# A change to a kernel

A Trainium2 kernel in raw Bass. Each change is traced through the code before it is run; then its result is given, and at the end why.

## The inputs

From the reference program:

~~~python
D_MODEL = 1024
BATCH = 1
SEQ = 1024
DEPTH = 1
DEC_BATCH = 8
DEC_SEQ = 16
PAST_LEN = 512
CHUNK = 64
RMS_EPS = 1e-6
L2_EPS = 1e-6
A_HEADS = 8
A_HEAD_DIM = 64
A_WIDTH = A_HEADS * A_HEAD_DIM
A_PREV_CHUNKS = 8
A_REACH = A_PREV_CHUNKS * CHUNK
A_BAND = A_REACH + CHUNK
MAX_REL = 128
B_HEADS = 4
B_DK = 128
B_DV = 128
B_KW = B_HEADS * B_DK
B_VW = B_HEADS * B_DV
B_CONV_CH = 2 * B_KW + B_VW
CONV_WIDTH = 4
D_FF = 4 * D_MODEL
IN_SPLIT_SIZES = (A_WIDTH, A_WIDTH, A_WIDTH, B_CONV_CH, B_VW, B_HEADS, B_HEADS, D_MODEL, D_MODEL)
IN_COLS = sum(IN_SPLIT_SIZES)
kernel_name = "hybrid_chunkband_attn_gated_deltanet_step"
_drawn_inputs = setup_inputs
def setup_inputs(seed: int = 0) -> dict:
    key = jax.random.key(seed)
    ks = jax.random.split(key, 24)
    f32 = jnp.float32
    cache_len = min(A_REACH, PAST_LEN)
    def nrm(k, shape, scale):
        return jax.random.normal(k, shape, f32) * scale
    def gain(k, shape):
        return 1.0 + 0.02 * jax.random.normal(k, shape, f32)
    return {
        'x_prompt': nrm(ks[0], (BATCH, SEQ, D_MODEL), 1.0),
        'x_sample': nrm(ks[1], (DEC_BATCH, DEC_SEQ, D_MODEL), 1.0),
        'cache_attn_k': nrm(ks[2], (DEPTH, DEC_BATCH, cache_len, A_HEADS, A_HEAD_DIM), 1.0),
        'cache_attn_v': nrm(ks[3], (DEPTH, DEC_BATCH, cache_len, A_HEADS, A_HEAD_DIM), 1.0),
        'state_conv': nrm(ks[4], (DEPTH, DEC_BATCH, CONV_WIDTH - 1, B_CONV_CH), 1.0),
        'state_delta': nrm(ks[5], (DEPTH, DEC_BATCH, B_HEADS, B_DK, B_DV), B_DK ** -0.5),
        'norm_mix_pre': gain(ks[6], (DEPTH, D_MODEL)),
        'w_in': nrm(ks[7], (DEPTH, D_MODEL, IN_COLS), D_MODEL ** -0.5),
        'rel_bias': nrm(ks[8], (DEPTH, A_HEADS, 2 * MAX_REL + 1), 0.2),
        'conv_w': nrm(ks[9], (DEPTH, CONV_WIDTH, B_CONV_CH), CONV_WIDTH ** -0.5),
        'a_log': jnp.log(jax.random.uniform(ks[10], (DEPTH, B_HEADS), f32, 1.0, 16.0)),
        'dt_bias': nrm(ks[11], (DEPTH, B_HEADS), 0.1),
        'delta_norm_w': gain(ks[12], (DEPTH, B_DV)),
        'w_proj_a': nrm(ks[13], (DEPTH, A_WIDTH, D_MODEL), A_WIDTH ** -0.5),
        'w_proj_b': nrm(ks[14], (DEPTH, B_VW, D_MODEL), B_VW ** -0.5),
        'w_out': nrm(ks[15], (DEPTH, D_MODEL, D_MODEL), D_MODEL ** -0.5),
        'norm_mix_post': gain(ks[16], (DEPTH, D_MODEL)),
        'norm_mlp_pre': gain(ks[17], (DEPTH, D_MODEL)),
        'w_up': nrm(ks[18], (DEPTH, D_MODEL, D_FF), D_MODEL ** -0.5),
        'w_down': nrm(ks[19], (DEPTH, D_FF, D_MODEL), D_FF ** -0.5),
        'norm_mlp_post': gain(ks[20], (DEPTH, D_MODEL)),
    }
def setup_inputs(seed=0):
    import zlib
    import numpy as np
    out = dict(_drawn_inputs(seed))
    spreads = {}
    factors = {'dt_bias': 3.915,
     'delta_norm_w': 37.28,
     'norm_mix_post': 10.265,
     'norm_mlp_pre': 37.399,
     'norm_mlp_post': 64.425,
     'rel_bias': 6.114,
     'cache_attn_k': 3.377}
    for name, (base, spread) in spreads.items():
        noise = np.random.default_rng([zlib.crc32(name.encode()), seed]).standard_normal(out[name].shape)
        drawn = base * np.exp(spread * noise) if base else spread * noise
        out[name] = __import__('jax').numpy.asarray(drawn.astype(out[name].dtype))
    for name, factor in factors.items():
        out[name] = (out[name] * factor).astype(out[name].dtype)
    return out
~~~

## The kernel

This version passes the check below. Parts that the changes do not touch are left out, as marked.

~~~python
import math
from contextlib import ExitStack
import concourse.bass as bass
from concourse import mybir
ALU = mybir.AluOpType
ACT = mybir.ActivationFunctionType
AX = mybir.AxisListType
F32 = mybir.dt.float32
F32R = mybir.dt.float32r
P = 128
D = 1024
DC = D // P
TP = 1024
NB, TS = 8, 16
T = TP + NB * TS
NT = T // P
NPT = TP // P
TG, NTG = 384, T // 384
AH, AD = 8, 64
AW = AH * AD
REACH = 512
NR = 128
HB, DK = 4, 128
CW = 4
CONV = 3 * HB * DK
CC = CONV // P
FF = 4 * D
EPS = 1e-6
NEG = -1.0e30
COL_Z = 3 * AW + CONV
COL_AB = COL_Z + HB * DK
COL_GATE = COL_AB + 2 * HB
# ... lines 33 to 38 stand in the diff
    shape = list(a.shape)
    shape[at] = n
# ... lines 41 to 43 left out
def sems(env, tag, *names):
    made = [env.nc.alloc_semaphore(name=f"{tag}_{n}") for n in names]
    env.sems += made
    return made
# ... lines 48 to 50 left out
    env.sems = []
def weight_pipe(env, tag, memory):
    w = Env()
    w.raw, w.hi, w.lo = memory
    w.landed = sems(env, tag, *[f"w_landed{i}" for i in range(WRING)])
    w.hi_made, w.lo_made, w.prod = sems(env, tag, "w_hi_made", "w_lo_made", "prod")
    return w
def slab_memory(env, tag, c):
    return [[c.enter_context(env.nc.sbuf_tensor(f"{tag}_{kind}{i}", [P, DC, P], dt)) for i in range(WRING)]
            for kind, dt in (("w_raw", F32), ("w_hi", F32R), ("w_lo", F32R))]
def load_slab(sp, w, i, s, src):
    sp.wait_ge(w.lo_made, 2 * i + s + 1)
    sp.dma_start(w.raw[s][:, :, :], src).then_inc(w.landed[s], 16)
def split_hi(act, w, i, s, last=None):
    act.wait_ge(w.landed[s], 16 * i + 16)
    act.wait_ge(*(last or (w.prod, NTG * (2 * i + s + 1))))
    act.activation(w.hi[s][:, :, :], w.raw[s][:, :, :], ACT.Copy).then_inc(w.hi_made, 1)
def split_lo(pool, w, i, s):
# ... lines 69 to 80 stand in the diff
    return pool.affine_select(out=out, in_=out, compare_op=op, fill=fill, base=base,
                              pattern=pattern, channel_multiplier=cm)
def stage_norm_in(env):
    nc, I = env.nc, env.inp
    squared, rooted, inv, diag_made, turned, gained, hi_made, lo_even, lo_odd, const, st_turned, st_copied, vec, gain_in = sems(
        env, "n", "squared", "rooted", "inv", "diag_made", "turned", "gained", "hi_made", "lo_even", "lo_odd",
        "const", "st_turned", "st_copied", "vec", "gain_in")
    xl = sems(env, "n", *[f"x_landed{t}" for t in range(NT)])
    wab_clear, = sems(env, "n", "wab_clear")
    RING, HRING = 4, 6
    with ExitStack() as c:
# ... lines 92 to 98 left out
        st = c.enter_context(nc.sbuf_tensor("n_state", [NB * (CW - 1), CONV], F32))
        own = [c.enter_context(nc.psum_tensor(f"n_ps{i}", [P, 512], F32)) for i in range(2)]
        banks = [own[0], own[1], env.ps[NTG - 1], env.ps[2 * NTG - 1]]
        ps = [bank[:, :].rearrange("p (k t) -> p k t", t=P) for bank in banks]
# ... lines 103 to 108 left out
        w = env.w_in_pipe
        w_in = I["w_in"].rearrange("l (c p) n -> p (l c) n", p=P)
# ... lines 111 to 117 stand in the diff
        def gain(dve, g):
            dve.wait_ge(turned, g + 1)
# ... lines 120 to 198 left out
        def _(pool):
# ... lines 200 to 215 left out
            pool.sem_inc(w.lo_made, WRING)
# ... lines 217 to 219 left out
                    split_lo(pool, w, 0, SLAB_AT.index(t + 1))
        @block.tensor
# ... lines 222 to 236 stand in the diff
                pe.wait_ge(diag_made, t + 1)
                for g in (2 * t, 2 * t + 1):
# ... lines 239 to 258 left out
def stage_in_proj(env):
    nc, I = env.nc, env.inp
    with ExitStack() as c:
        w = env.w_in_pipe
        free, out_s0, out_s1, ab_made, conv_in, conv_y, conv_c, silued, tail, halo = sems(
            env, "i", "free", "sent0", "sent1", "ab_made", "conv_in", "conv_y", "conv_c", "silued", "tail", "halo")
        ab_rows, ab_read, gated, gact = sems(env, "i", "ab_rows", "ab_rows_read", "gates_dve", "gates_act")
        sent = (out_s0, out_s1)
        env.proj_sent = [(sem, 16 * (sum(NSLAB) // 2) + 16) for sem in sent]
        prod = w.prod
# ... lines 269 to 275 left out
        st = [staged(f"i_out{i}", [P, T]) for i in range(2)]
# ... lines 277 to 279 left out
        ps = env.ps
# ... lines 281 to 287 left out
        block = c.enter_context(nc.Block())
        NA, NZ = 3 * AW // P, COL_Z // P
# ... lines 290 to 296 stand in the diff
                for s in range(2):
                    load_slab(sp, w, i, s, w_in[:, :, bass.ds((2 * i + s) * P, P)])
            for s in range(2):
                sp.wait_ge(sent[s], 16 * (NA // 2) + 16)
            for dst, row, sem in ((env.v, 2 * AW, env.v_in), (env.q, 0, env.qk_in), (env.k, AW, env.qk_in)):
# ... lines 302 to 312 left out
        def store(act, i, s):
            act.dma_start(env.proj[bass.ds((2 * i + s) * P, P), :], st[s][:, :]).then_inc(sent[s], 16)
        @block.scalar
        def _(act):
            for s in range(2):
                split_hi(act, w, 1, s)
                act.wait_ge(free, 3 * s + 3 + CREDIT)
                act.dma_start(env.proj[s * P:(s + 1) * P, :], st[s][:, :]).then_inc(sent[s], 16)
# ... lines 321 to 324 left out
            act.activation(sp_e[:, :, :], sp_e[:, :, :], ACT.Exp, scale=-1.0).then_inc(gact, 1)
            act.wait_ge(gact, 3)
# ... lines 327 to 332 stand in the diff
                        split_hi(act, w, i + 1, s)
                        evacuated(i, s)
                        store(act, i, s)
# ... lines 336 to 345 left out
            with act.Fori(NZ // 2, NZ // 2 + 2) as i:
                for s in range(2):
                    split_hi(act, w, i + 1, s)
                    evacuated(i, s)
                    act.wait_ge(sent[s], 16 * i + 16)
# ... lines 351 to 360 stand in the diff
        def _(dve):
            dve.sem_inc(free, CREDIT)
            for s in range(2):
                dve.sem_inc(sent[s], 16)
# ... lines 365 to 377 left out
            for x in range(2):
                part = slice(64 * x, 64 * x + 64)
# ... lines 380 to 390 left out
            step(dve.scalar_tensor_tensor(out=sp_e[:, :, :], in0=sp_m[:, :, :], scalar=2.0, in1=at_[:, :, :],
                                          op0=ALU.mult, op1=ALU.subtract))
            dve.wait_ge(gact, 4)
# ... lines 394 to 409 stand in the diff
                    n = 2 * i + s - NA
                    cc = n
# ... lines 412 to 453 left out
            with dve.Fori(NZ // 2, NZ // 2 + 2) as i:
                for s in range(2):
                    dve.wait_ge(silued, 2 * i + s - NA + 1)
# ... lines 457 to 463 stand in the diff
            for g in range(NTG):
# ... lines 465 to 473 stand in the diff
                first = TP + 64 * n if n < 2 else 64 * (n - 2)
                for x in range(2):
# ... lines 476 to 490 stand in the diff
    KEYS = 5 * P
    STEP = AH + 1
    NU = NPT * STEP
# ... lines 494 to 502 stand in the diff
        env, "a", "ext_made", "pre_made", "pre_read_act", "pre_read_dve", "bias_made", "saved")
    s_made, s_read, s_part, p_made, p_scaled = sems(
        env, "a", "s_made", "s_read", "s_part", "p_made", "p_scaled")
    tr_made, tr_read, av_made, av_read, r_made, qd_made, tk_made, tk_read = sems(
        env, "a", "tr_made", "tr_read", "av_made", "av_read", "r_made", "qd_made", "tk_made", "tk_read")
    with ExitStack() as c:
        def sb(name, shape):
            return c.enter_context(nc.sbuf_tensor("a_" + name, shape, F32))
        q, k, v = env.q, env.k, env.v
        vt = sb("v_tok", [P, NT, AW])
        k_out = nc.alloc_sbuf_tensor_at("a_k_out", [P, NT - NPT // 2, AW], F32, offset=env.ob_at)
        tail_out = nc.alloc_sbuf_tensor_at("a_tail_out", [ROWS, CONV], F32,
                                           offset=env.ob_at + 4 * (NT - NPT // 2) * AW)
        bias = sb("bias", [P, AH, KEYS])
        FAR = KEYS - 2 * P
        bias_s = sb("bias_s", [P, REACH + TS])
        bias_own = sb("bias_own", [P, 2 * P - TS])
        rb = sb("rb", [AH, 2 * NR + 1])
        spare = env.ob_at + 4 * (NT - NPT // 2) * AW + 4 * CONV
# ... lines 522 to 531 stand in the diff
            f"a_s{i}", [P, KEYS], F32, offset=late + 4 * KEYS * (i - 3)) for i in range(SR)]
        assert late + 8 * KEYS + 8 * P <= env.c_at + 16 * T
        nmax, rsum, rinv = sb("nmax", [P, SR]), sb("rsum", [P, SR]), sb("rinv", [P, SR])
        part = sb("part", [P, 1])
# ... lines 536 to 551 stand in the diff
            return b * STEP + AH
        def keys_of(u):
# ... lines 554 to 559 stand in the diff
            return keys_of(u)[2] if prompt(u) else 5
        def tiles(u):
            return sum(1 + (blocks(n) > 4) for n in range(u))
        def group(u):
            return 5 * (u // STEP) + u % STEP // 2
# ... lines 565 to 572 left out
        STEPS = NU + 8
        side = {j: n for n, j in enumerate(j for st in range(STEPS) for j in side_jobs(st))}
        @block.sync
        def _(sp):
            sp.dma_start(rb[:, :], I["rel_bias"].rearrange("l h r -> (l h) r")).then_inc(rb_in, 16)
            sp.wait_ge(ext_made, 2)
            sp.dma_start(scratch, ext[:, :]).then_inc(ext_out, 16)
# ... lines 580 to 599 stand in the diff
            for name, src in (("k", k_out[:, 0:half, :]), ("v", vt[:, half:NPT, :])):
                sp.dma_start(O_[f"prompt_{name}"].rearrange("l a (t p) h d -> p (l a t) (h d)", p=P),
                             src).then_inc(saved, 16)
            for name, src in (("k", k_out[:, half, :]), ("v", vt[:, NPT, :])):
                sp.dma_start(O_[f"sample_{name}"].rearrange("l b t h d -> (l b t) (h d)"),
                             src).then_inc(saved, 16)
            sp.dma_start(O_["prompt_conv"].rearrange("l a w c -> (l a w) c"),
# ... lines 607 to 619 stand in the diff
            done = 0
            def step(ins):
# ... lines 622 to 624 left out
                pool.wait_ge(picked, done)
# ... lines 626 to 653 left out
            for x in range(2):
                part = slice(64 * x, 64 * x + 64)
# ... lines 656 to 664 left out
            step(pool.tensor_copy(bias[:, :, 0:FAR], bc(bias[:, :, FAR], 2, FAR)))
            pool.memset(bias[64:P, :, 0:64], NEG).then_inc(far_made, 1)
# ... lines 667 to 672 stand in the diff
            bank = banks[n % 4]
            if kind == "v":
# ... lines 675 to 683 left out
        def _(act):
            for n in range(0, NPRE, 2):
                pre_read(act, n, lambda d, x: act.activation(d, x, ACT.Copy), pre_a)
            def turned(u):
                act.wait_ge(tr_made, tiles(u) + 1)
                if u == AH + 2:
                    act.wait_ge(saved, 16 * 6)
                if u >= 4:
                    act.wait_ge(av_made, group(u - 4) + 1)
                n = min(blocks(u), 4) * P
                act.activation(turned_p(u)[:, 0:n], TR[:, 0:n], ACT.Copy).then_inc(tr_read, 1)
# ... lines 695 to 700 stand in the diff
                if kind == "X":
                    stood = TK[:, 0:P].rearrange("p (j w q) -> p j w q", w=2, q=TS)
                    act.activation(env.oa[0:64, :, TP + TS * x:TP + TS * (x + 1)], stood[0:64, :, 0, :], ACT.Copy)
                    act.activation(env.oa[64:P, :, TP + TS * x:TP + TS * (x + 1)], stood[64:P, :, 1, :], ACT.Copy
# ... lines 705 to 713 stand in the diff
                if st < NU:
                    n = keys_of(st)[2] * P if prompt(st) else KEYS
                    act.wait_ge(s_read, st + 1)
                    if st >= SR:
                        act.wait_ge(r_made, st - SR + 1)
                    x = s[st % SR][:, 0:n]
                    act.activation(x, x, ACT.Exp, scale=-1.0, bias=nmax[:, st % SR:st % SR + 1],
# ... lines 721 to 726 stand in the diff
            dve.tensor_scalar(ext[:, 0:2 * P], rb[:, 1:2 * NR + 1], 1.0 / SC, None, ALU.mult).then_inc(ext_made, 1)
            dve.tensor_scalar(ext[:, 2 * P:3 * P], rb[:, 2 * NR:2 * NR + 1].to_broadcast([AH, P]), 1.0 / SC, None, ALU.mult
                              ).then_inc(ext_made, 1)
            for i in range(2):
                dve.memset(qd[i][:, :, :], 0.0).then_inc(qd_made, 1)
            dve.memset(bias_own[:, :], NEG).then_inc(bias_made, 1)
# ... lines 733 to 736 left out
            dve.memset(bias[0:64, :, KEYS - 64:], NEG).then_inc(bias_made, 1)
            dve.wait_ge(bias_made, 2)
# ... lines 739 to 745 stand in the diff
                    dve.wait_ge(p_made, u - SR + 1)
                least = nmax[:, r:r + 1]
                if prompt(u):
                    b, h, n, _ = keys_of(u)
# ... lines 750 to 769 stand in the diff
                dve.wait_ge(p_made, u + 1)
# ... lines 771 to 776 left out
            def out(u):
                dve.wait_ge(av_made, group(u) + 1)
                if prompt(u):
# ... lines 780 to 783 left out
                    dve.tensor_copy(env.oa[:, h // 2, b * P:(b + 1) * P], O[:, 0:P]).then_inc(av_read, 1)
                else:
# ... lines 786 to 791 stand in the diff
                    if prompt(st):
                        soft(st + 1)
                if st + 1 < NU and not prompt(st + 1):
# ... lines 795 to 797 left out
                    if b >= 2:
                        dve.wait_ge(s_made, stream(b - 2) + 1)
# ... lines 800 to 805 left out
                if 0 <= u < NU and (u % STEP % 2 or not prompt(u)):
                    out(u)
# ... lines 808 to 813 stand in the diff
                if n >= 4:
# ... lines 815 to 834 left out
            def scores_pair(u):
# ... lines 836 to 859 stand in the diff
                if u:
# ... lines 861 to 869 left out
            def side_turn(j):
                kind, x = j
                if side[j]:
                    pe.wait_ge(tk_read, side[j])
                if kind == "X":
                    pe.wait_ge(av_read, group(stream(x)) + 1)
# ... lines 876 to 884 stand in the diff
                pe.wait_ge(tr_read, tiles(u + 2))
                if u:
                    pe.wait_ge(av_read, group(u))
                b, h, n, k0 = keys_of(u)
# ... lines 889 to 893 left out
                last.then_inc(av_made, 1)
            def values_stream(u):
# ... lines 896 to 917 stand in the diff
                        values_stream(u)
                    elif u % STEP % 2:
# ... lines 920 to 922 left out
def stage_delta(env):
    nc, I, O_ = env.nc, env.inp, env.out
# ... lines 925 to 936 left out
    STEPS = ["pair", "turn", "x0", "x0t"] + [f"{j}{x}" for j in range(1, len(LEVELS)) for x in "ab"] + ["solve"]
# ... lines 938 to 977 left out
        last = GROUPS[-1]
# ... lines 979 to 983 left out
        kind, n, s = item
# ... lines 985 to 998 left out
        for kind in ("grp", "prep", "scan", "heads", "fin"):
# ... lines 1000 to 1004 left out
        for kind in ("grp", "prep", "scan", "heads", "fin"):
# ... lines 1006 to 1018 left out
    z_in, sq_made, gates, gsum, gexp, cleared, dstep, osq, own, sent, mem4_made = sems(
        env, "d", "z_landed", "sq_made", "gates", "gate_sums", "gate_exps", "cleared", "dstep", "o_squared",
        "state_sent", "states_sent", "member4")
    st_l, = sems(env, "d", "states_landed")
    ahead0, ahead1, ahead_hi = sems(env, "d", "slab0_landed", "slab1_landed", "slab0_hi")
    with ExitStack() as c:
        def sb(name, shape):
            return c.enter_context(nc.sbuf_tensor("d_" + name, shape, F32))
# ... lines 1027 to 1037 left out
        KQ = [sb(f"kq{i}", [P, 2, 2, L]) for i in range(4)]
# ... lines 1039 to 1047 left out
        S, Sd = sb("state", [P, 2, 2, P]), sb("state_decayed", [P, 2, 2, P])
# ... lines 1049 to 1065 left out
        B = [c.enter_context(nc.psum_tensor(f"d_B{i}", [P, 512], F32)) for i in range(8)]
# ... lines 1067 to 1623 left out
def stage_tail(env):
    nc, I, O_ = env.nc, env.inp, env.out
    NP_, ND = FF // (2 * P), 2 * NT
# ... lines 1627 to 1647 left out
    hi_made, lo_made = sems(env, "t", "slab_hi", "slab_lo")
# ... lines 1649 to 1661 left out
    sq3, root3, inv3, y3_made, out_pool, out_dve, sent, base3, gained3 = sems(
        env, "t", "acc_squared", "root3", "inv3", "y3_made", "out_pool", "out_dve", "sent", "last_mean", "last_gained")
    with ExitStack() as c:
# ... lines 1665 to 1708 left out
        B = [c.enter_context(nc.psum_tensor(f"t_B{i}", [P, 512], F32)) for i in range(8)]
# ... lines 1710 to 1729 left out
        def group(g):
            return slice(g * TG, (g + 1) * TG)
# ... lines 1732 to 1755 left out
            def gates(i):
                m, g = MSTEP[i]
                if i >= G4:
                    sp.wait_ge(ml_made, i - G4 + 1)
                row = (NSLAB[0] + m) * P
                for k in range(2):
                    sp.dma_start(gate[i % G4][:, k, :], env.proj[row + k * D:row + k * D + P, group(g)]
                                 ).then_inc(g_in[i % G4], 16)
# ... lines 1764 to 2125 left out
        def _(pe):
# ... lines 2127 to 2199 left out
            def row_pair(i, d, first, last):
# ... lines 2201 to 2203 left out
                for a in range(2):
                    h, lo = (flat(x) for x in made_in(("d", i, a)))
                    for p_, q_ in ((f_lo[i % 2][a], h), (f_hi[i % 2][a], lo), (f_hi[i % 2][a], h)):
                        done = pe.matmul(B[(ND * min(i, NP_ - 2) + d) % 4][:, :], p_[:, tile(t)], q_[:, cols],
# ... lines 2208 to 2249 left out
def build(nc, inp, out):
    with ExitStack() as ctx:
        env = Env()
        env.nc, env.inp, env.out, env.sems = nc, inp, out, []
        def sb(name, shape, dt=F32, c=ctx):
            return c.enter_context(nc.sbuf_tensor(name, shape, dt))
        env.ident = sb("ident", [P, P])
        env.eps = sb("eps", [P, 1])
        env.gains = sb("gains", [P, 1, DC])
        env.proj = nc.dram_tensor("proj", [sum(NSLAB) * P, T], F32).ap()
        env.resid = nc.dram_tensor("resid", [NT, P, D], F32).ap()
        env.arena = (nc.sbuf_base + 31) // 32 * 32
        env.both = sb("oa_ob", [P, DC, T])
        env.oa, env.ob = env.both[:, 0:4, :], env.both[:, 4:8, :]
        env.ob_at = env.arena + DC * T // 2 * 4
        env.tail_at = env.arena + DC * T * 4
        top = nc.sbuf_usable_end // 32 * 32 - 4 * SLAB
        env.raw = [nc.alloc_sbuf_tensor_at(f"t_raw{i}", [P, DC, P], F32, offset=top + i * SLAB) for i in range(2)]
        env.hi0, env.lo0 = (nc.alloc_sbuf_tensor_at(f"t_{kind}0", [P, DC, P], F32R, offset=top + (2 + i) * SLAB)
                            for i, kind in enumerate(("hi", "lo")))
        env.top = top
        with ExitStack() as mix:
# ... lines 2272 to 2286 left out
            env.c0 = nc.alloc_sbuf_tensor_at("d_c0", [P, CC, 256], F32, offset=env.c_at)
            env.conv_tail = sb("conv_tail", [P, CC, (NB + 1) * (CW - 1)], c=mix)
# ... lines 2289 to 2296 stand in the diff
                    env.credit = 2 * NTG
                    env.ps = [xc.enter_context(nc.psum_tensor(f"i_ps{i}", [P, 512], F32)) for i in range(2 * NTG)]
                    stage_norm_in(env)
                    env.q, env.k, env.v = (
                        qkv.enter_context(nc.sbuf_tensor(n, [P, 4, T], F32, side="right")) for n in ("q", "k", "v"))
# ... lines 2302 to 2314 left out
def kernel(**inputs):
# ... lines 2316 to 2321 left out
    for name in _INS:
        a = _np.ascontiguousarray(inputs[name])
        arrays[f"in_{name}"] = a
        inp[name] = nc.dram_tensor(f"in_{name}", a.shape, _mybir.dt.from_np(a.dtype), kind="ExternalInput").ap()
# ... lines 2326 to 2330 left out
~~~

## The check

Each version is built for the chip and then run in the instruction-level simulator with its race detector on. The run must end, and the outputs must be finite and agree with the reference within bounds. A version can fail by a data race, a semaphore race, a deadlock, NaN or inf, wrong values, a read of memory that it has not written, or a refusal by the build. The simulator fills memory that was never written with NaN and refuses most reads of bytes that still belong to an earlier tile. The race detector takes semaphore waits and drains, with what follows from them, as order. Queue order serves between TensorE's matmuls and transposes, except in the row-tile case below; on another engine it does not order a compute instruction's write after an earlier compute instruction's read, whatever the distance. It also counts as data races, when nothing orders them, two engines on one PSUM bank and 32-partition quadrant, reads included; two matmuls from different row tiles of one tiling mode into one bank and quadrant; and two Pool instructions in which different Q7 cores both read or both write the same 16 partitions, the cores being counted from each operand's start partition. A wait on an engine's compute instruction covers its earlier compute instructions. Most reads of SBUF or PSUM bytes last written under another tensor's name are refused, padding included.

## Change 1, to the kernel above

~~~diff
--- before.py
+++ after.py
@@ -33,6 +33,7 @@
 NSLAB = (COL_AB // P, 2 * D // P)
 LEVELS = (1, 2, 4, 8, 16, 32)
 WRING = 2
+KEPT = T - TG
 SLAB = 4 * DC * P
 def bc(ap, at, n):
     a = ap.unsqueeze(at)
@@ -69,12 +70,12 @@
     pool.wait_ge(w.hi_made, 2 * i + s + 1)
     pool.tensor_tensor(w.lo[s][:, :, :], w.raw[s][:, :, :], w.hi[s][:, :, :].bitcast(F32),
                        ALU.subtract).then_inc(w.lo_made, 1)
-def slab_products(pe, w, s, x_hi, x_lo, out, chunks, tokens):
+def slab_products(pe, w, s, x_hi, x_lo, out, chunks):
     n = 3 * len(chunks)
     k = 0
     for c in chunks:
         for a, b in ((w.lo, x_hi), (w.hi, x_lo), (w.hi, x_hi)):
-            last = pe.matmul(out, a[s][:, c, :], b[:, c, tokens], start=k == 0, stop=k == n - 1)
+            last = pe.matmul(out, a[s][:, c, :], b[:, c, :], start=k == 0, stop=k == n - 1)
             k += 1
     return last
 def select(pool, out, pattern, base, cm, fill=0.0, op=ALU.is_ge):
@@ -111,7 +112,8 @@
         AHEAD = 2
         SLAB_AT = (4, 5)
         def out_of(x_part, g):
-            return x_part[:, 4 * (g % 2):4 * (g % 2) + 4, (g // 2) * P:(g // 2 + 1) * P]
+            t = g // 2
+            return x_part[t // 3][:, 4 * (g % 2):4 * (g % 2) + 4, t % 3 * P:(t % 3 + 1) * P]
         def split(act, g):
             act.wait_ge(gained, g + 1)
             act.activation(out_of(env.x_hi, g), h[:, g % HRING, :, :], ACT.Copy).then_inc(hi_made, 1)
@@ -222,15 +224,14 @@
         def _(pe):
             pe.sem_inc(w.prod, env.credit)
             def products(sl, g, part):
-                tokens = slice(g * TG, (g + 1) * TG)
                 if part == 0:
                     pe.wait_ge(w.lo_made, sl + 1 + WRING)
                     pe.wait_ge(lo_even, NTG * (g + 1))
                     pe.wait_ge(lo_odd, NTG * (g + 1))
                 for cc in range(part * DC // 2, (part + 1) * DC // 2):
-                    for a, b in ((w.lo, env.x_hi), (w.hi, env.x_lo), (w.hi, env.x_hi)):
-                        last = pe.matmul(env.ps[NTG * sl + g][:, 0:TG], a[sl][:, cc, :], b[:, cc, tokens],
-                                         start=cc == 0 and a is w.lo, stop=cc == DC - 1 and a is w.hi and b is env.x_hi)
+                    for a, b in ((w.lo, env.x_hi[g]), (w.hi, env.x_lo[g]), (w.hi, env.x_hi[g])):
+                        last = pe.matmul(env.ps[NTG * sl + g][:, 0:TG], a[sl][:, cc, :], b[:, cc, :],
+                                         start=cc == 0 and a is w.lo, stop=cc == DC - 1 and a is w.hi and b is env.x_hi[g])
                 if part == 1:
                     last.then_inc(w.prod, 1)
             for t in range(NT):
@@ -290,7 +291,10 @@
         NS = sum(NSLAB)
         w_in = I["w_in"].rearrange("l (c p) n -> p (l c) n", p=P)
         HALF = NS // 2
+        GATES_AT = NSLAB[0] // 2
         CREDIT = env.credit
+        def counts(g, groups):
+            return NTG - g if g == groups - 1 else 1
         @block.sync
         def _(sp):
             with sp.Fori(1, NSLAB[0] // 2) as i:
@@ -327,6 +331,8 @@
             act.activation(sp_e[:, :, :], sp_e[:, :, :], ACT.Ln, bias=1.0).then_inc(gact, 1)
             def evacuated(i, s):
                 act.wait_ge(free, 3 * (2 * i + s) + 3 + CREDIT)
+            def store_gates(i, s):
+                act.dma_start(env.proj[bass.ds((2 * i + s) * P, P), 0:KEPT], st[s][:, 0:KEPT]).then_inc(sent[s], 16)
             def plain(a, b):
                 with act.Fori(a, b) as i:
                     for s in range(2):
@@ -351,10 +357,14 @@
                     act.activation(st[s][:, :], y[s][:, :], ACT.Silu).then_inc(silued, 1)
                     act.wait_ge(silued, 2 * i + s - NA + 3)
                     store(act, i, s)
-            plain(NZ // 2 + 2, HALF - 1)
+            with act.Fori(GATES_AT, HALF - 1) as i:
+                for s in range(2):
+                    split_hi(act, w, i + 1, s)
+                    evacuated(i, s)
+                    store_gates(i, s)
             for s in range(2):
                 evacuated(HALF - 1, s)
-                store(act, HALF - 1, s)
+                store_gates(HALF - 1, s)
             act.wait_ge(env.v_in, 16)
             act.wait_ge(env.qk_in, 32)
         @block.vector
@@ -394,16 +404,16 @@
             step(dve.tensor_tensor(sp_m[:, :, :], sp_m[:, :, :], sp_e[:, :, :], ALU.add))
             step(dve.tensor_scalar(sp_m[:, :, :], sp_m[:, :, :], -1.0, None, ALU.mult))
             step(dve.tensor_tensor(env.g[:, :, :], sp_m[:, :, :], bc(env.alog[:, :], 1, 2 * NT), ALU.mult))
-            def plain(a, b):
+            def plain(a, b, groups):
                 with dve.Fori(a, b) as i:
                     for s in range(2):
                         dve.wait_ge(sent[s], 16 * i + 16)
-                        for g in range(NTG):
+                        for g in range(groups):
                             m = 3 * (2 * i + s) + g
                             dve.wait_ge(prod, m + 1 + CREDIT)
                             dve.tensor_copy(st[s][:, g * TG:(g + 1) * TG],
-                                            ps[3 * s + g][:, 0:TG]).then_inc(free, 1)
-            plain(1, NA // 2)
+                                            ps[3 * s + g][:, 0:TG]).then_inc(free, counts(g, groups))
+            plain(1, NA // 2, NTG)
             dve.wait_ge(halo, 2)
             with dve.Fori(NA // 2, NZ // 2) as i:
                 for s in range(2):
@@ -457,7 +467,7 @@
                     for g in range(NTG):
                         dve.wait_ge(prod, 3 * (2 * i + s) + g + 1 + CREDIT)
                         dve.tensor_copy(y[s][:, g * TG:(g + 1) * TG], ps[3 * s + g][:, 0:TG]).then_inc(free, 1)
-            plain(NZ // 2 + 2, HALF)
+            plain(GATES_AT, HALF, NTG - 1)
         @block.tensor
         def _(pe):
             pe.wait_ge(ab_land, 16)
@@ -465,9 +475,9 @@
                 if g == 2:
                     pe.wait_ge(ab_read, 2)
                 for k in range(2 * DC):
-                    part = (env.x_lo, env.x_hi)[k // DC]
+                    part = (env.x_lo, env.x_hi)[k // DC][g]
                     last = pe.matmul(rows[g][32 * (k % 4):32 * (k % 4) + 32, 0:TG], wab[:, k % DC, :],
-                                     part[:, k % DC, g * TG:(g + 1) * TG].bitcast(F32), start=k < 4, stop=k >= 2 * DC - 4)
+                                     part[:, k % DC, :].bitcast(F32), start=k < 4, stop=k >= 2 * DC - 4)
                 last.then_inc(ab_rows, 1)
             pe.wait_ge(ab_read, NTG + 1)
             for n in range(2 * NT):
@@ -476,15 +486,17 @@
                     last = pe.matmul(pab[64 * x:64 * x + 64, n, :], ab_row[:, first:first + 64],
                                      strips[:, :], start=True, stop=True)
             last.then_inc(ab_made, 1)
-            with pe.Fori(1, HALF) as i:
-                for s in range(2):
-                    pe.wait_ge(w.lo_made, 2 * i + s + 1 + WRING)
-                    for g in range(NTG):
-                        m = 3 * (2 * i + s) + g
-                        pe.wait_ge(free, m + 1)
-                        last = slab_products(pe, w, s, env.x_hi, env.x_lo, ps[3 * s + g][:, 0:TG],
-                                             range(DC), slice(g * TG, (g + 1) * TG))
-                        last.then_inc(prod, 1)
+            def slabs(a, b, groups):
+                with pe.Fori(a, b) as i:
+                    for s in range(2):
+                        pe.wait_ge(w.lo_made, 2 * i + s + 1 + WRING)
+                        for g in range(groups):
+                            m = 3 * (2 * i + s) + g
+                            pe.wait_ge(free, m + 1)
+                            last = slab_products(pe, w, s, env.x_hi[g], env.x_lo[g], ps[3 * s + g][:, 0:TG], range(DC))
+                            last.then_inc(prod, counts(g, groups))
+            slabs(1, GATES_AT, NTG)
+            slabs(GATES_AT, HALF, NTG - 1)
 def stage_attention(env):
     nc, I, O_ = env.nc, env.inp, env.out
     SC = AD ** -0.5
@@ -494,9 +506,9 @@
     SR = 5
     HIST = CW - 1
     ROWS = (NB + 1) * HIST
-    k_l0, v_l0, k_l1, v_l1 = sems(env, "a", "k_cache_landed0", "v_cache_landed0", "k_cache_landed1",
-                                  "v_cache_landed1")
-    k_landed, v_landed = (k_l0, k_l1), (v_l0, v_l1)
+    k_landed, v_landed = sems(env, "a", "k_cache_landed", "v_cache_landed")
+    w_landed, w_hi_made, w_lo_made, g_prod, g_free, g_sent = sems(
+        env, "a", "gate_w_landed", "gate_w_hi", "gate_w_lo", "gate_products", "gate_read", "gates_sent")
     rb_in, ext_out, hank_in, sb_in, picked = sems(env, "a", "rb_in", "ext_out", "hank_in", "sb_in", "picked")
     far_made, = sems(env, "a", "far_made")
     ext_made, pre_made, pre_a, pre_d, bias_made, saved = sems(
@@ -522,10 +534,9 @@
         ext = nc.alloc_sbuf_tensor_at("a_ext", [AH, 3 * P], F32, offset=spare)
         so = nc.alloc_sbuf_tensor_at("a_stream_out", [P, P], F32, offset=spare + 12 * P)
         assert spare + 16 * P <= env.tail_at
-        kc = [sb(f"k_cache{i}", [P, 4, AW]) for i in range(2)]
-        vc = [sb(f"v_cache{i}", [P, 4, AW]) for i in range(2)]
-        kt = [sb(f"k_cache_t{i}", [P, 4, REACH]) for i in range(2)]
-        hank = kt[0][:, :, :].rearrange("p a b -> p (a b)").rearrange("p (h m) -> p h m", m=2 * P)
+        kc, vc = sb("k_cache", [P, 4, AW]), sb("v_cache", [P, 4, AW])
+        kt = sb("k_cache_t", [P, 4, REACH])
+        hank = kt[:, :, :].rearrange("p a b -> p (a b)").rearrange("p (h m) -> p h m", m=2 * P)
         qd = [sb(f"q_diag{i}", [P, 4, 2 * TS]) for i in range(2)]
         late = env.c_at + 4 * CC * 256
         s = [sb(f"s{i}", [P, KEYS]) if i < 3 else nc.alloc_sbuf_tensor_at(
@@ -536,16 +547,27 @@
         pt = [sb(f"p_t{i}", [P, KEYS]) if i < 2 else nc.alloc_sbuf_tensor_at(
             f"a_p_t{i}", [P, KEYS], F32, offset=env.ob_at + 4 * KEYS * (i - 2)) for i in range(4)]
         first_pt = [nc.alloc_sbuf_tensor_at(f"a_first_p_t{i}", [P, P], F32, offset=late + 8 * KEYS + 4 * P * i) for i in range(2)]
-        S = [c.enter_context(nc.psum_tensor(f"a_S{i}", [P, 1024], F32)) for i in range(2)]
+        SB = c.enter_context(nc.psum_tensor("a_S", [P, 1536], F32))
         TR = c.enter_context(nc.psum_tensor("a_TR", [P, 1024], F32))
-        TK, O = (c.enter_context(nc.psum_tensor(f"a_{name}", [P, 512], F32)) for name in ("TK", "O"))
+        TK, O, GP = (c.enter_context(nc.psum_tensor(f"a_{name}", [P, 512], F32)) for name in ("TK", "O", "GP"))
+        NGATE, GSTEPS, GSTART = NSLAB[1], 4, 4
+        w_raw = nc.alloc_sbuf_tensor_at("a_gate_w", [P, DC, P], F32, offset=env.c_at)
+        w_at = (env.c_at + SLAB, env.ob_at + 8 * KEYS)
+        w_hi, w_lo = ([nc.alloc_sbuf_tensor_at(f"a_gate_w_{kind}{i}", [P, DC, P], F32R, offset=w_at[i] + k * SLAB)
+                       for i in range(2)] for k, kind in enumerate(("hi", "lo")))
+        g_out = [nc.alloc_sbuf_tensor_at(f"a_gate_out{i}", [P, TG], F32,
+                                         offset=env.ob_at + 8 * KEYS + 2 * SLAB + 4 * TG * i) for i in range(2)]
+        assert 8 * KEYS + 2 * SLAB + 8 * TG <= 4 * (NT - NPT // 2) * AW + 4 * CONV and 3 * SLAB <= 4 * CC * 256
+        def gate_part(st):
+            n = st - GSTART
+            return divmod(n, GSTEPS) if 0 <= n < NGATE * GSTEPS else (None, None)
         scratch = nc.dram_tensor("bias_ext", [AH, 3 * P], F32).ap()
         overlap = bass.AP(scratch.tensor, 0, [[1, P], [3 * P, AH], [1, 2 * P]])
         block = c.enter_context(nc.Block())
         PRE = ([("v", t) for t in range(NT)] + [("k", t) for t in range(NPT // 2, NT)]
                + [("tail", t) for t in range(CC // 4)] + [("bias", t) for t in range(AH // 2)])
         NPRE = len(PRE)
-        banks = [S[0][:, 0:512], S[0][:, 512:1024], S[1][:, 0:512], S[1][:, 512:1024]]
+        banks = [SB[:, 0:512], SB[:, 512:1024], SB[:, 1024:1536], GP[:, :]]
         def prompt(u):
             return u % STEP < AH
         def stream(b):
@@ -554,6 +576,11 @@
             b, h = divmod(u, STEP)
             n = min(b + 1, 5)
             return b, h, n, (b - n + 1) * P
+        def scores_at(u, a, z):
+            first = 0 if u % 2 == 0 else 1536 - (keys_of(u)[2] * P if prompt(u) else KEYS)
+            return SB[:, first + a:first + z]
+        def stream_scores(u):
+            return (SB[:, 0:REACH], SB[:, REACH:KEYS]) if u % 2 == 0 else (SB[:, 1024:1536], SB[:, 1024 - P:1024])
         def turned_p(u):
             return first_pt[u % 4 - 2] if u < AH and u % 4 > 1 else pt[u % 4]
         def blocks(u):
@@ -580,20 +607,29 @@
             sp.wait_ge(ext_out, 16)
             sp.dma_start(hank, overlap).then_inc(hank_in, 16)
             def load_k(b):
-                if b >= 2:
-                    sp.wait_ge(tk_made, side["K", 4 * (b - 2) + 3] + 1)
-                sp.dma_start(kc[b % 2][:, :, :], I["cache_attn_k"][0, b].rearrange("(t p) h d -> p t (h d)", p=P)
-                             ).then_inc(k_landed[b % 2], 16)
+                if b:
+                    sp.wait_ge(tk_made, side["K", 4 * (b - 1) + 3] + 1)
+                sp.dma_start(kc[:, :, :], I["cache_attn_k"][0, b].rearrange("(t p) h d -> p t (h d)", p=P)
+                             ).then_inc(k_landed, 16)
             def load_v(b):
-                if b >= 2:
-                    sp.wait_ge(av_made, group(stream(b - 2)) + 1)
-                sp.dma_start(vc[b % 2][:, :, :], I["cache_attn_v"][0, b].rearrange("(t p) h d -> p t (h d)", p=P)
-                             ).then_inc(v_landed[b % 2], 16)
-            for b in range(2):
-                load_k(b)
-                load_v(b)
+                if b:
+                    sp.wait_ge(av_made, group(stream(b - 1)) + 1)
+                sp.dma_start(vc[:, :, :], I["cache_attn_v"][0, b].rearrange("(t p) h d -> p t (h d)", p=P)
+                             ).then_inc(v_landed, 16)
+            w_in = I["w_in"].rearrange("l (c p) n -> p (l c) n", p=P)
+            def load_gate_w(n):
+                if n:
+                    sp.wait_ge(w_lo_made, n)
+                sp.dma_start(w_raw[:, :, :], w_in[:, :, COL_GATE + n * P:COL_GATE + (n + 1) * P]).then_inc(w_landed, 16)
+            def store_gate(n):
+                sp.wait_ge(g_free, n + 1)
+                row = (NSLAB[0] + n) * P
+                sp.dma_start(env.proj[row:row + P, KEPT:T], g_out[n % 2][:, :]).then_inc(g_sent, 16)
+            load_k(0)
+            load_v(0)
             sp.wait_ge(pre_d, (NPRE) // 2)
             sp.wait_ge(pre_a, (NPRE + 1) // 2)
+            load_gate_w(0)
             for h in range(AH):
                 sp.dma_start(bias_s[h * TS:(h + 1) * TS, FAR:], bias[0:TS, h, FAR:FAR + P + TS]).then_inc(sb_in, 16)
             half = NPT // 2
@@ -607,13 +643,24 @@
                          tail_out[0:HIST, :]).then_inc(saved, 16)
             sp.dma_start(O_["sample_conv"].rearrange("l b w c -> (l b w) c"),
                          tail_out[HIST:ROWS, :]).then_inc(saved, 16)
+            for st in range(STEPS):
+                n, part_ = gate_part(st)
+                if part_ == 0 and n + 1 < NGATE:
+                    load_gate_w(n + 1)
+                if part_ == 2 and n:
+                    store_gate(n - 1)
+                b, h = divmod(st, STEP)
+                if h == 7 and b + 1 < NB:
+                    load_k(b + 1)
+                if h == 5 and 0 < b < NB:
+                    load_v(b)
+            store_gate(NGATE - 1)
+            sp.wait_ge(g_prod, NGATE)
             for a, ts in ((0, TP), (P, 0)):
                 sp.dma_start(env.c0[:, :, a:a + P], env.proj[3 * AW:3 * AW + CONV, ts:ts + P].rearrange(
                     "(c p) t -> p c t", p=P)).then_inc(env.c_in, 16)
-            for b in range(2, NB):
-                load_k(b)
-                load_v(b)
             sp.wait_ge(saved, 16 * 6)
+            sp.wait_ge(g_sent, 16 * NGATE)
             sp.wait_ge(env.c_in, 32)
         @block.gpsimd
         def _(pool):
@@ -667,6 +714,10 @@
             pool.wait_ge(far_made, 1)
             pool.wait_ge(sb_in, 16 * AH)
             pool.tensor_copy(bias_s[:, 0:FAR], bc(bias_s[:, FAR], 1, FAR)).then_inc(far_made, 1)
+            for n in range(NGATE):
+                pool.wait_ge(w_hi_made, 2 * n + 2)
+                pool.tensor_tensor(w_lo[n % 2][:, :, :], w_raw[:, :, :], w_hi[n % 2][:, :, :].bitcast(F32), ALU.subtract
+                                   ).then_inc(w_lo_made, 1)
         def pre_read(eng, n, copy, sem):
             kind, t = PRE[n]
             eng.wait_ge(pre_made, n + 1)
@@ -695,6 +746,14 @@
                 if blocks(u) > 4:
                     act.wait_ge(tr_made, tiles(u + 1))
                     act.activation(turned_p(u)[:, n:KEYS], TR[:, n:KEYS], ACT.Copy).then_inc(tr_read, 1)
+            def gate_high(n, half):
+                act.wait_ge(w_landed, 16 * n + 16)
+                if n >= 2:
+                    act.wait_ge(g_prod, n - 1)
+                if n == 1:
+                    act.wait_ge(saved, 16 * 6)
+                cs = slice(4 * half, 4 * half + 4)
+                act.activation(w_hi[n % 2][:, cs, :], w_raw[:, cs, :], ACT.Copy).then_inc(w_hi_made, 1)
             def side_out(j):
                 kind, x = j
                 act.wait_ge(tk_made, side[j] + 1)
@@ -705,9 +764,9 @@
                                    ).then_inc(tk_read, 1)
                 else:
                     b, pair = divmod(x, 4)
-                    if b >= 2:
-                        act.wait_ge(s_made, stream(b - 2) + 1)
-                    act.activation(kt[b % 2][:, pair, :], TK[:, :], ACT.Copy).then_inc(tk_read, 1)
+                    if b:
+                        act.wait_ge(s_made, stream(b - 1) + 1)
+                    act.activation(kt[:, pair, :], TK[:, :], ACT.Copy).then_inc(tk_read, 1)
             for st in range(STEPS):
                 if 0 <= st - 3 < NU:
                     turned(st - 3)
@@ -721,6 +780,11 @@
                                    accum_out=rsum[:, st % SR:st % SR + 1]).then_inc(p_made, 1)
                 for j in side_jobs(st):
                     side_out(j)
+                if st in (1, 2):
+                    gate_high(0, st - 1)
+                n, part_ = gate_part(st)
+                if part_ in (2, 3) and n + 1 < NGATE:
+                    gate_high(n + 1, part_ - 2)
         @block.vector
         def _(dve):
             dve.wait_ge(rb_in, 16)
@@ -739,7 +803,7 @@
             n_qd = 2
             def soft(u):
                 r = u % SR
-                x, ps = s[r], S[u % 2]
+                x = s[r]
                 dve.wait_ge(s_made, u + 1)
                 if u >= SR:
                     dve.wait_ge(tr_made, tiles(u - SR + 1))
@@ -750,20 +814,21 @@
                     W = n * P
                     if n > 2:
                         dve.wait_ge(far_made, 1)
-                    dve.tensor_tensor_reduce(x[:, 0:W], ps[:, 0:W], bias[:, h, KEYS - W:], -SC, -NEG, ALU.add, ALU.min,
+                    dve.tensor_tensor_reduce(x[:, 0:W], scores_at(u, 0, W), bias[:, h, KEYS - W:], -SC, -NEG, ALU.add, ALU.min,
                                              least).then_inc(s_read, 1)
                 else:
                     b = u // STEP
+                    cached, own = stream_scores(u)
                     if b == 0:
                         dve.wait_ge(sb_in, 16 * AH)
                         dve.tensor_copy(bias_own[:, P - TS:P], bias_s[:, REACH:]).then_inc(bias_made, 1)
                         dve.wait_ge(far_made, 2)
-                    dve.tensor_tensor_reduce(x[:, 0:REACH], ps[:, 0:REACH], bias_s[:, 0:REACH], -SC, -NEG, ALU.add, ALU.min,
+                    dve.tensor_tensor_reduce(x[:, 0:REACH], cached, bias_s[:, 0:REACH], -SC, -NEG, ALU.add, ALU.min,
                                              part[:, 0:1]).then_inc(s_part, 1)
                     dve.wait_ge(s_part, b + 1)
                     if b == 0:
                         dve.wait_ge(bias_made, 3)
-                    dve.tensor_tensor_reduce(x[:, REACH:KEYS], ps[:, REACH:KEYS], bias_own[:, P - TS - TS * b:2 * P - TS - TS * b], -SC, part[:, 0:1],
+                    dve.tensor_tensor_reduce(x[:, REACH:KEYS], own, bias_own[:, P - TS - TS * b:2 * P - TS - TS * b], -SC, part[:, 0:1],
                                              ALU.add, ALU.min, least).then_inc(s_read, 1)
             def recip(u):
                 r = u % SR
@@ -786,6 +851,13 @@
                     if u >= STEP:
                         dve.wait_ge(tk_made, side["X", u // STEP - 1] + 1)
                     dve.tensor_copy(so[:, :], O[:, 0:P]).then_inc(av_read, 1)
+            def gate_out(n):
+                dve.wait_ge(g_prod, n + 1)
+                if n == 0:
+                    dve.wait_ge(saved, 16 * 6)
+                if n >= 2:
+                    dve.wait_ge(g_sent, 16 * (n - 1))
+                dve.tensor_copy(g_out[n % 2][:, :], GP[:, 0:TG]).then_inc(g_free, 1)
             for st in range(STEPS):
                 if st < NU and (st % STEP % 2 == 0 or not prompt(st)):
                     soft(st)
@@ -808,6 +880,9 @@
                 u = st - 1
                 if 0 <= u < NU:
                     recip(u)
+                n, part_ = gate_part(st)
+                if part_ == GSTEPS - 2:
+                    gate_out(n)
         @block.tensor
         def _(pe):
             for n, (kind, t) in enumerate(PRE):
@@ -836,24 +911,29 @@
                 if u:
                     pe.wait_ge(s_read, u)
                 b, h, n, k0 = keys_of(u)
-                for a in range(0, n * P, 512):
-                    z = min(n * P, a + 512)
-                    for i in range(2):
-                        half = slice(AD * i, AD * i + AD)
-                        last = pe.matmul(S[(u + i) % 2][:, a:z], q[half, h // 2, b * P:(b + 1) * P],
-                                         k[half, h // 2, k0 + a:k0 + z], start=True, stop=True)
-                        if z == n * P:
-                            last.then_inc(s_made, 1)
+                W = n * P
+                if n < 5:
+                    parts = ((0, 0, W, 1), (1, 0, W, 1))
+                else:
+                    e = u % 2
+                    parts = ((e, 512, W, 0), (1 - e, P, W, 0), (e, 0, 512, 1), (1 - e, 0, P, 1))
+                for i, a, z, done in parts:
+                    half = slice(AD * i, AD * i + AD)
+                    last = pe.matmul(scores_at(u + i, a, z), q[half, h // 2, b * P:(b + 1) * P],
+                                     k[half, h // 2, k0 + a:k0 + z], start=True, stop=True)
+                    if done:
+                        last.then_inc(s_made, 1)
             def scores_stream(u):
-                pe.wait_ge(s_read, u - 1)
-                ps, b = S[u % 2], u // STEP
+                pe.wait_ge(s_read, u)
+                b = u // STEP
+                cached, own = stream_scores(u)
                 pe.wait_ge(tk_read, side["K", 4 * b + 3] + 1)
                 pe.wait_ge(qd_made, 2 + 2 * (b + 1))
                 for j in range(4):
-                    pe.matmul(ps[2 * TS * j:2 * TS * (j + 1), 0:REACH], qd[b % 2][:, j, :], kt[b % 2][:, j, :],
+                    pe.matmul(cached[2 * TS * j:2 * TS * (j + 1), :], qd[b % 2][:, j, :], kt[:, j, :],
                               start=True, stop=True)
                 for j in range(4):
-                    last = pe.matmul(ps[2 * TS * j:2 * TS * (j + 1), REACH:KEYS], qd[b % 2][:, j, :], k[:, j, TP:T],
+                    last = pe.matmul(own[2 * TS * j:2 * TS * (j + 1), :], qd[b % 2][:, j, :], k[:, j, TP:T],
                                      start=True, stop=True)
                 last.then_inc(s_made, 1)
             def turn(u):
@@ -876,9 +956,9 @@
                     last = pe.transpose(TK[:, 0:P], so[:, :], env.ident[:, :])
                 else:
                     b, pair = divmod(x, 4)
-                    pe.wait_ge(k_landed[b % 2], 16 * (b // 2 + 1))
+                    pe.wait_ge(k_landed, 16 * (b + 1))
                     for t in range(4):
-                        last = pe.transpose(TK[:, t * P:(t + 1) * P], kc[b % 2][:, t, pair * P:(pair + 1) * P],
+                        last = pe.transpose(TK[:, t * P:(t + 1) * P], kc[:, t, pair * P:(pair + 1) * P],
                                             env.ident[:, :])
                 last.then_inc(tk_made, 1)
             def values_pair(u):
@@ -896,22 +976,39 @@
                 pe.wait_ge(tr_read, tiles(u + 1))
                 pe.wait_ge(av_read, group(u))
                 b = u // STEP
-                pe.wait_ge(v_landed[b % 2], 16 * (b // 2 + 1))
+                pe.wait_ge(v_landed, 16 * (b + 1))
                 for i in range(5):
                     for j in range(4):
-                        vals = vc[b % 2][:, i, j * P:(j + 1) * P] if i < 4 else vt[:, NPT, j * P:(j + 1) * P]
+                        vals = vc[:, i, j * P:(j + 1) * P] if i < 4 else vt[:, NPT, j * P:(j + 1) * P]
                         rows = slice(2 * TS * j, 2 * TS * (j + 1))
                         last = pe.matmul(O[rows, 0:P], pt[u % 4][:, i * P + 2 * TS * j:i * P + 2 * TS * (j + 1)],
                                          vals, start=i == 0, stop=i == 4)
                 last.then_inc(av_made, 1)
+            def gates(n, cc):
+                if cc == 0:
+                    pe.wait_ge(w_lo_made, n + 1)
+                    if n:
+                        pe.wait_ge(g_free, n)
+                h, lo, xh, xl = w_hi[n % 2], w_lo[n % 2], env.x_hi[NTG - 1], env.x_lo[NTG - 1]
+                for a, b in ((lo, xh), (h, xl), (h, xh)):
+                    last = pe.matmul(GP[:, 0:TG], a[:, cc, :], b[:, cc, :],
+                                     start=cc == 0 and a is lo, stop=cc == DC - 1 and a is h and b is xh)
+                if cc == DC - 1:
+                    last.then_inc(g_prod, 1)
             for st in range(STEPS):
+                n, part_ = gate_part(st)
                 if st < NU:
                     if not prompt(st):
                         scores_stream(st)
                     elif st % STEP % 2 == 0:
                         scores_pair(st)
+                if n is not None and part_ < 3:
+                    gates(n, 3 * part_)
                 if 0 <= st - 3 < NU:
                     turn(st - 3)
+                if n is not None:
+                    for cc in range(3 * part_ + 1, min(3 * part_ + 3, DC)):
+                        gates(n, cc)
                 u = st - 5
                 if 0 <= u < NU:
                     if not prompt(u):
@@ -2289,8 +2386,10 @@
             env.ab = sb("ab", [P, 2 * NT, 2, 2], c=mix)
             env.qk_in, env.v_in, env.c_in = sems(env, "a", "qk_in", "v_in", "c_in")
             with ExitStack() as qkv:
+                last_hi, last_lo = (sb(f"x_{kind}{NTG - 1}", [P, DC, TG], F32R, qkv) for kind in ("hi", "lo"))
                 with ExitStack() as xc:
-                    env.x_hi, env.x_lo = sb("x_hi", [P, DC, T], F32R, xc), sb("x_lo", [P, DC, T], F32R, xc)
+                    env.x_hi, env.x_lo = ([sb(f"x_{kind}{g}", [P, DC, TG], F32R, xc) for g in range(NTG - 1)] + [kept]
+                                          for kind, kept in (("hi", last_hi), ("lo", last_lo)))
                     env.wab = sb("w_ab", [P, DC, 32], c=xc)
                     env.w_in_pipe = weight_pipe(env, "i", slab_memory(env, "i", xc))
                     env.ab_land, = sems(env, "i", "ab_land")
~~~

### Trace

1. Hunks in order.
- `KEPT = 768`. `slab_products` loses `tokens`. Norm and in-projection index `x_hi[g]`, `x_lo[g]`.
- In-projection: gate slabs (28 to 43) do two token groups, `counts` pads `free` and `prod`, and `store_gates` writes columns 0:768.
- Attention semaphores: `k_landed`, `v_landed` become single; six gate semaphores are added.
- Attention SBUF: single `kc`, `vc`, `kt`; `w_raw`, `w_hi`, `w_lo`, `g_out` sit at fixed offsets.
- PSUM: `SB` has 3 banks, `TR` 2, and `TK`, `O`, `GP` 1 each. `banks`, `scores_at` and `stream_scores` change.
- SP: a step loop of loads and gate stores, with the c0 load later. Pool: `w_lo`. ACT: `gate_high`, `kt` wait. DVE: new score views, `gate_out`. PE: new `scores_pair`, `scores_stream`, `gates`.
- `build`: `last_hi`, `last_lo` live in `qkv`.

2. In-projection counts. NSLAB is (28, 16), so GATES_AT = 14 = NZ//2 + 2 and HALF = 22. For `groups = 2`, `counts(0)` is 1 and `counts(1)` is 3 - 1 = 2, three per slab as before. Slab 30, g = 1: PE waits `free` ≥ 92 with credit 6, so 86 real. Slab 28's first copy gives 85 and its second 87, so both are required. DVE waits `prod` ≥ 3·30+1+6, then +2+6, met by the +1 and +2 steps. `evacuated` needs 3·30+3+6, met after the second copy. The first trip, slab 2, is unchanged. These counters hold.

3. Space. `last_hi` and `last_lo` cost 2·8·384·4 = 24576 bytes. The dropped `kc`, `vc`, `kt` copies free 3·8192 = 24576. The x parts total 73728 bytes in the earlier stages, as before. PSUM is 3+2+3 = 8 banks. In the `ob` region, 5120 + 8192 + 3072 = 16384 against 10240 + 6144 = 16384. At `c_at`, 3·4096 = 12288 against 4·12·256 = 12288. Both asserts hold with equality, and `late` starts at 12288.

4. Aliases. Does slab 1's high part overwrite `k_out` while it is being sent? `gate_high(1, ...)` runs `act.wait_ge(saved, 16 * 6)`, the full total; Pool follows through `w_hi_made`. `g_out` has the same wait in `gate_out(0)`. c0 overwrites `w_raw` and slot 0 only after `sp.wait_ge(g_prod, NGATE)`, which comes after every split and product. Each name is written before it is read.

5. Gate pipeline. 16 slabs by 4 steps cover st 4 to 67, within STEPS = 80. PE issues cc 0,1,2 in part 0, 3,4,5 in part 1 and 6,7 in part 2. Slab 0: ACT splits at st 1 and 2, Pool follows, PE waits `w_lo_made` ≥ 1 at st 4. Slab 1 is loaded from SP st 4 and split at st 6 and 7, then needed at st 8. Slab 15 is split at st 62 and 63 and needed at 64. `gate_high(2)` waits `g_prod` ≥ 1, reached at st 6. `GP` is overwritten only after `g_free` ≥ n. No cycle appears.

6. Single caches. `load_k(1)` waits `tk_made` for K job 3, and `load_v(1)` at st 14 waits for the values of stream 0, which PE issues at st 13. Successive loads on `k_landed` or `v_landed` are thus serial. The `side_jobs` lines are left out, so whether a K job of stream b comes before stream b-1 cannot be settled here. `w_landed` is serial through `w_lo_made`.

7. Does `g_sent` serve two output slots safely? `gate_out(2)` waits `g_sent` ≥ 16, meant for store 0. SP issues store 1 after `g_free` ≥ 2, with no wait on `g_sent`. So store 1 may be in flight together with store 0 before DVE's wait passes. The Trainium skill's DMA page says two DMAs in flight on one semaphore can fill each other's count, and asks for one semaphore per in-flight slot. Nothing printed orders store 1's increments after that wait. This is a possible semaphore race, though four steps of time usually separate the stores.

8. Score placement. With W ≤ 512 the even unit uses 0:W in bank 0 and the odd one ends at 1536 in bank 2. With W = 640 (b ≥ 4), even is 0:640 and odd is 896:1536. Both touch bank 1, at 512:640 and 896:1024. Does the new issue order keep them apart?

Take u = 36 (b = 4, h = 0, e = 0). PE issues:
- unit 36, 512:640, into bank 1, from q/k partitions 0:64;
- unit 37, 128:640, at 1024:1536, bank 2;
- unit 36, 0:512, bank 0, with `s_made` to 37;
- unit 37, 0:128, at 896:1024, bank 1, from partitions 64:128, with `s_made` to 38.

`soft(36)` does `dve.wait_ge(s_made, u + 1)`, which is 37, and then reads `scores_at(u, 0, W)`, 0:640, bank 1 included. PE's fourth matmul writes bank 1 on all quadrants with no wait after the 37. The other waits in `soft` (`tr_made`, `p_made`, `far_made`) concern older units or the bias. The PSUM page of the Trainium skill says that a TensorE write and a VectorE read of one bank and quadrant collide even at disjoint columns. Nothing orders these two.

9. The first and fourth matmuls also come from different 64-row tiles into bank 1, the same quadrants. PE queue order does not serve across row tiles, and no PE wait stands between them. That is a second unordered pair.

10. An odd u, for example 46 - 1 = 45 (b = 5, h = 0), gives e = 1. The third matmul belongs to unit 46 yet raises `s_made` to 46. `soft(45)` waits for exactly 46 and reads its own 0:128 at 896:1024, which the fourth matmul is still to write. This one concerns the very same bytes.

11. Stream units. Even: banks 0 and 1; odd: banks 2 and 1. `scores_stream` waits `s_read` ≥ u, so all earlier reads are over, and the next pair waits likewise. Its matmuls use full rows in four separate column strips. These close.

12. Weighing. The bank 1 sharing of `scores_pair` for b ≥ 4 has no ordering on any schedule, in three forms: DVE read against PE write, two row tiles, and the early count for odd u. The `g_sent` sharing is met at an earlier step, but whether it shows depends on store timing. The forecast is a data race on the middle bank of `SB`, with a semaphore race on `g_sent` as the main rival.

Verdict before the run: it fails with a data race (chance of passing: 7 in 100).

### Result

The version failed with a semaphore race.

~~~text
SemaphoreRace: DVE (I-2992) waits for semaphore $154 a_gates_sent >= 16, which can be met by SP (I-1834) (incremented it to 16) and also by SP (I-1838) (incremented it to 32): on hardware the wait may pass after either.
~~~

## Trying a fix

Step 7 found this. SP (I-1834) and SP (I-1838) are stores 0 and 1 on `a_gates_sent`, and DVE's wait for 16 is in `gate_out(2)`. Each store must follow the full previous count. Steps 8 to 10 also hold, so `scores_pair` is mended here too.

~~~diff
--- before.py
+++ after.py
@@ -511,5 +511,5 @@
         env, "a", "gate_w_landed", "gate_w_hi", "gate_w_lo", "gate_products", "gate_read", "gates_sent")
     rb_in, ext_out, hank_in, sb_in, picked = sems(env, "a", "rb_in", "ext_out", "hank_in", "sb_in", "picked")
-    far_made, = sems(env, "a", "far_made")
+    far_made, s_split = sems(env, "a", "far_made", "s_split")
     ext_made, pre_made, pre_a, pre_d, bias_made, saved = sems(
         env, "a", "ext_made", "pre_made", "pre_read_act", "pre_read_dve", "bias_made", "saved")
@@ -624,4 +624,6 @@
             def store_gate(n):
                 sp.wait_ge(g_free, n + 1)
+                if n:
+                    sp.wait_ge(g_sent, 16 * n)
                 row = (NSLAB[0] + n) * P
                 sp.dma_start(env.proj[row:row + P, KEPT:T], g_out[n % 2][:, :]).then_inc(g_sent, 16)
@@ -917,11 +919,15 @@
                 else:
                     e = u % 2
-                    parts = ((e, 512, W, 0), (1 - e, P, W, 0), (e, 0, 512, 1), (1 - e, 0, P, 1))
+                    small, large = ((512, W), (0, P)), ((0, 512), (P, W))
+                    parts = ((0, *large[e], 0), (0, *small[e], 2), (1, *small[1 - e], 1), (1, *large[1 - e], 1))
                 for i, a, z, done in parts:
                     half = slice(AD * i, AD * i + AD)
                     last = pe.matmul(scores_at(u + i, a, z), q[half, h // 2, b * P:(b + 1) * P],
                                      k[half, h // 2, k0 + a:k0 + z], start=True, stop=True)
-                    if done:
+                    if done == 1:
                         last.then_inc(s_made, 1)
+                    elif done == 2:
+                        last.then_inc(s_split, 1)
+                        pe.wait_ge(s_split, 4 * (b - 4) + h // 2 + 1)
             def scores_stream(u):
                 pe.wait_ge(s_read, u)
~~~

Store n now follows `g_sent` at 16n, so its increments come after those that any DVE wait counted. In `scores_pair`, `s_split` orders the two row tiles in the middle bank. The first `s_made` comes once unit u and both middle pieces are written; the last matmul touches only the other unit's outer bank. `s_split` counts 1 to 16. The cost is one semaphore. Left-out `side_jobs` and pre-stage waits remain the main risk. Chance of passing: 76 in 100.

The patched version passed the check.

The run confirms that with both patches no fault is left that the check finds, though it was not run on a chip. "Each store must follow the full previous count" is too strong: a semaphore per slot would do. So `sp.wait_ge(g_sent, 16 * n)` cures the race with more order than needed, and gives up two gate stores in flight together. "The cost is one semaphore" leaves that out, and also the 16 waits of PE on `s_split`. No run left the `scores_pair` hunk out, so its need rests on steps 8 to 10 and not on a run.

## Why change 1 failed

The deciding rule is in the message, and the Trainium skill's DMA page agrees with it: DMAs in flight together can fill each other's count. Among DMAs that raise one semaphore by 16 each, an increment that a wait did not count is safe only if it is ordered after the wait or after the increments that the wait counted. Before the change, gate slabs were stored through `sent[s]`, one semaphore for each slot. A chip can be harmed: if DVE passes early, it overwrites `g_out[0]` while store 0 still reads it.

The trace in hindsight. Step 7 found the fault with the right semaphore, value and pair. Step 12 then ranked it second: "whether it shows depends on store timing". That was assumed. The check asks whether different increments can meet a wait, and step 7 had already shown that nothing orders store 1's increments after the wait, so the report does not need the stores to overlap in a given run. The printed steps also put it first: `gate_out(2)` comes at st 14, while the first five-block pair comes at st 36.

The bank 1 faults of steps 8 to 10 hold by the printed lines, but no run reported them. The patched version reorders those matmuls in the same patch, so its pass does not show what the check would have said of them.

To carry over. When several DMAs raise one semaphore, check that before each wait on it no DMA that the wait does not count can already be issued, unless that DMA was itself held until the counted ones had landed. If one can, the shared semaphore is a certain finding for this check, and it should be ranked by where it is met, not by how likely an overlap is.
